# A change to a kernel

A Trainium2 kernel in Tile. Each change is traced through the code before it is run; then its result is given, and at the end why.

## The inputs

From the reference program:

~~~python
D_MODEL = 1024
BATCH = 1
SEQ = 512
DEPTH = 1
N_META = 16
GDN_HEADS = 8
GDN_DK = 128
GDN_DV = 128
CONV_WIDTH = 4
CHUNK = 64
ATT_HEADS = 8
ATT_KV_HEADS = 2
ATT_HD = 128
ATT_GROUP = ATT_HEADS // ATT_KV_HEADS
IDX_HEADS = 8
IDX_HD = 64
TOPK_MAX = 256
Q_BLOCK = 128
ROPE_THETA = 10000.0
D_FF = 4 * D_MODEL
EPS = 1e-6
GDN_QK_W = GDN_HEADS * GDN_DK
GDN_V_W = GDN_HEADS * GDN_DV
ATT_Q_W = ATT_HEADS * ATT_HD
ATT_KV_W = ATT_KV_HEADS * ATT_HD
SPLITS = (GDN_QK_W, GDN_QK_W, GDN_V_W, GDN_V_W, GDN_HEADS, GDN_HEADS,
          ATT_Q_W, ATT_KV_W, ATT_KV_W, IDX_HEADS * IDX_HD, IDX_HD, IDX_HEADS,
          D_MODEL, D_MODEL)
N_IN = sum(SPLITS)
kernel_name = "hybrid_gdn_dsa_gated_block"
_drawn_inputs = setup_inputs
def setup_inputs(seed: int = 0) -> dict:
    key = jax.random.key(seed)
    ks = jax.random.split(key, 20)
    f32 = jnp.float32
    def nrm(k, shape, scale):
        return jax.random.normal(k, shape, f32) * scale
    def gain(k, shape):
        return 1.0 + 0.02 * jax.random.normal(k, shape, f32)
    dt = jnp.exp(jax.random.uniform(ks[5], (DEPTH, GDN_HEADS), f32, math.log(1e-3), math.log(1e-1)))
    return {
        "x": jax.random.normal(ks[0], (BATCH, SEQ, D_MODEL), f32),
        "meta_tokens": nrm(ks[1], (N_META, D_MODEL), 1.0),
        "pre_mix_norm": gain(ks[2], (DEPTH, D_MODEL)),
        "w_in": nrm(ks[3], (DEPTH, D_MODEL, N_IN), D_MODEL ** -0.5),
        "conv_w": nrm(ks[4], (DEPTH, CONV_WIDTH, 2 * GDN_QK_W + GDN_V_W), CONV_WIDTH ** -0.5),
        "a_log": jnp.log(jax.random.uniform(ks[6], (DEPTH, GDN_HEADS), f32, 1.0, 16.0)),
        "dt_bias": jnp.log(jnp.expm1(dt)),
        "gdn_norm": gain(ks[7], (DEPTH, GDN_DV)),
        "w_branch_gdn": nrm(ks[8], (DEPTH, GDN_V_W, D_MODEL), GDN_V_W ** -0.5),
        "w_branch_dsa": nrm(ks[9], (DEPTH, ATT_Q_W, D_MODEL), ATT_Q_W ** -0.5),
        "w_out": nrm(ks[10], (DEPTH, D_MODEL, D_MODEL), D_MODEL ** -0.5),
        "post_mix_norm": gain(ks[11], (DEPTH, D_MODEL)),
        "pre_mlp_norm": gain(ks[12], (DEPTH, D_MODEL)),
        "w_up": nrm(ks[13], (DEPTH, D_MODEL, D_FF), D_MODEL ** -0.5),
        "w_down": nrm(ks[14], (DEPTH, D_FF, D_MODEL), D_FF ** -0.5),
        "post_mlp_norm": gain(ks[15], (DEPTH, D_MODEL)),
    }
def setup_inputs(seed=0):
    import zlib
    import numpy as np
    out = dict(_drawn_inputs(seed))
    spreads = {}
    factors = {'gdn_norm': 3.797, 'post_mix_norm': 3.79, 'pre_mlp_norm': 13.824, 'post_mlp_norm': 17.705}
    for name, (base, spread) in spreads.items():
        noise = np.random.default_rng([zlib.crc32(name.encode()), seed]).standard_normal(out[name].shape)
        drawn = base * np.exp(spread * noise) if base else spread * noise
        out[name] = __import__('jax').numpy.asarray(drawn.astype(out[name].dtype))
    for name, factor in factors.items():
        out[name] = (out[name] * factor).astype(out[name].dtype)
    return out
~~~

## The kernel

This version passes the check below. Parts that the changes do not touch are left out, as marked.

~~~python
import math
from contextlib import ExitStack
import numpy as np
import concourse.bass as bass
import concourse.tile as tile
from concourse import mybir
from concourse._compat import with_exitstack
F32 = mybir.dt.float32
F32R = mybir.dt.float32r
I32 = mybir.dt.int32
AF = mybir.ActivationFunctionType
ALU = mybir.AluOpType
AX = mybir.AxisListType
PSUM = bass.MemoryType.PSUM
DRAM = bass.MemoryType.DRAM
P = 128
D = 1024
KT = D // P
NM = 16
L = 512
T = NM + L
HT = T // 2
NH = 8
NT = L // P
DFF = 4096
EPS = 1e-6
BIG = 1e30
TOPK = 128
IDX_H = 8
IDX_D = 64
S4 = {"a": 4 * T, "b": 4 * L}
@with_exitstack
def hybrid_block(ctx: ExitStack, tc: tile.TileContext, io: dict, dbg=None):
    nc = tc.nc
    V, S, G, TE = nc.vector, nc.scalar, nc.gpsimd, nc.tensor
    def pool(name, bufs=1, stack=ctx, **kw):
        return stack.enter_context(tc.tile_pool(name=name, bufs=bufs, **kw))
    def f(ap):
        return ap.bitcast(F32)
    cst = pool("cst")
    wp = pool("wp")
    wk = pool("wk")
# ... lines 43 to 46 left out
    slots = pool("slots", stack=gctx)
    nctx = ExitStack()
    npool = pool("npool", stack=nctx, side="right")
    def ptile(name, p=None):
        return (p or pp).tile([P, 512], F32, tag="ps", name=name)
    def stile(name):
        return ptile(name, sp)
    def const(name, shape, dt=F32, tag=None):
        return cst.tile(shape, dt, tag=tag or name, name=name)
    ident = const("ident", [P, P])
    G.memset(ident, 0.0)
    G.affine_select(ident, ident, pattern=[[-1, P]], compare_op=ALU.not_equal, fill=1.0, base=0, channel_multiplier=1)
    tri1 = wk.tile([P, 2, P], F32, tag="tb", name="tri1", bufs=2)
# ... lines 60 to 73 left out
    def wload(src, n, name, spare=False):
        raw = wp.tile([P, 1024], F32, tag="raw", name=f"raw_{name}", bufs=2)
        nc.sync.dma_start(raw[:, :n], src)
        if spare:
            hi = wk.tile([P, 1024], F32R, tag="tb", name=f"hi_{name}", bufs=2)
            lo = cst.tile([P, 1024], F32R, tag="st", name=f"lo_{name}", bufs=2)
        else:
            hi, lo = (wp.tile([P, 1024], F32R, tag="hl", name=f"{x}_{name}", bufs=5) for x in ("hi", "lo"))
        S.copy(hi[:, :n], raw[:, :n])
        V.tensor_tensor(lo[:, :n], raw[:, :n], f(hi[:, :n]), ALU.subtract)
        return hi, lo
    def rsqrt(out, a, shape, tag):
        p, n = shape
        y, t, h = (wk.tile([P, 40], F32, tag=f"rs_{x}", name=f"{x}_{tag}")[:p, :n] for x in "yth")
# ... lines 88 to 97 left out
    def negabs(out, a):
        V.tensor_scalar(out.bitcast(I32), a.bitcast(I32), -(2**31), None, ALU.bitwise_or)
    def tokcols(t):
        return (0, NM) if t == 0 else (NM + (t - 1) * P, P)
    nhi = npool.tile([P, KT, T], F32R, name="nhi")
    nlo = npool.tile([P, KT, T], F32R, name="nlo")
    rb = const("rb", [P, T])
    sqs = wk.tile([P, T], F32, tag="ca", name="sqs", bufs=2)
    xr = slots.tile([P, KT, T], F32, tag="s1", name="xr")
    sq = [slots.tile([P, 4096], F32, tag=("s5", "s6")[x], name=f"sq{x}")[:, : 4 * T].rearrange("p (k t) -> p k t", t=T) for x in range(2)]
# ... lines 108 to 122 left out
    def token_scales():
# ... lines 124 to 133 left out
        def rows():
            pb, pc = stile("pb"), stile("pc")
            for t in range(5):
                c, n = tokcols(t)
                dg = wk.tile([P, P], F32, tag="cb", name=f"dg{t}", bufs=2)
                V.tensor_scalar(dg[:n, :n], ident[:n, :n], rn[:n, t : t + 1], None, ALU.mult)
                if t:
                    TE.matmul(pb[:, c - NM : c - NM + n], ones, dg, start=True, stop=True)
                else:
                    TE.matmul(pc[:, :n], ones[:n, :], dg[:n, :n], start=True, stop=True)
            S.copy(rb[:, :NM], pc[:, :NM])
            S.copy(rb[:, NM:], pb)
        return rn, rows
    marks, todo = [], []
    def later(keep=0, part=None):
        while len(todo) > keep:
            if part is None:
                todo.pop(0)()
            else:
                with tc.issue_after(marks[part].ins):
                    todo.pop(0)()
    def proj_a(w, name, moving=None, m=P, full=True):
        hi, lo = w
        mh, ml, base = moving if moving is not None else (nhi, nlo, 0 if full else NM)
        marks.clear()
        parts = [(ptile(f"pa_{name}_{i}"), c, HT) for i, c in enumerate((0, HT))] if full else [(ptile(f"pa_{name}"), 0, L)]
        for pt, c, n in parts:
            for k in range(KT):
                ws, ms = slice(k * m, (k + 1) * m), slice(base + c, base + c + n)
                TE.matmul(pt[:m, :n], hi[:, ws], mh[:, k, ms], start=(k == 0), stop=False)
                TE.matmul(pt[:m, :n], hi[:, ws], ml[:, k, ms], start=False, stop=False)
                mark = TE.matmul(pt[:m, :n], lo[:, ws], mh[:, k, ms], start=False, stop=(k == KT - 1))
                if k == KT - 1:
                    marks.append(mark)
        return parts
    misc = const("misc", [96, T])
    G.memset(misc[64:96, :], 0.0)
    for pt, c, n in proj_a(w_misc, "misc", m=88):
# ... lines 172 to 184 left out
    def small(name, n=5):
        return const(name, [P, n, NH])
# ... lines 187 to 224 left out
    gts = wk.tile([32, P + NM], F32, tag="cb", name="gts", bufs=2)
    V.tensor_copy(gts[:, 0:P], gtp[:32, 0:P])
    V.tensor_copy(gts[:NH, P : P + NM], gtp[:NH, P : P + NM])
    gcd = dr.tile([32, P], F32, name="gcd")
    gcdm = dr.tile([NH, NM], F32, name="gcdm")
    G.dma_start(gcd, gts[:, 0:P])
    G.dma_start(gcdm, gts[:NH, P : P + NM])
    E = slots.tile([P, 32, P], F32, tag="s2", name="E")
    for h in range(NH):
        G.dma_start(E[:, 4 * h : 4 * h + 4, :], gcd.rearrange("(o j h) c -> h o j c", o=1, h=NH)[h].broadcast_to([P, NT, P]))
    zsp = cst.tile([P, 1024], F32, tag="st", name="zsp", bufs=2)[:NM]
# ... lines 236 to 239 left out
    def decay_abs(h):
        e = E[:, 4 * h : 4 * h + 4, :]
        V.tensor_tensor(e, e, gc[:, 1:5, h : h + 1].to_broadcast([P, NT, P]), ALU.subtract)
        negabs(e, e)
# ... lines 244 to 246 left out
    def conv(g, c0, parts_of, out, name, wide=False):
        if wide:
            both = wk.tile([P, 2, T], F32, tag="tb", name=f"cb_{name}", bufs=2)
            cv, y = both[:, 0, :], both[:, 1, : T - c0]
        else:
            cv = wk.tile([P, T], F32, tag="cv", name=f"cv_{name}", bufs=2)
            y = wk.tile([P, T], F32, tag="y", name=f"cy_{name}", bufs=2)[:, : T - c0]
        for pt, c, n in parts_of:
# ... lines 255 to 263 left out
    kT = slots.tile([P, NH, T], F32, tag="s1", name="kT")
# ... lines 265 to 268 left out
    LD = 4 * (32 * P + 32)
    ld = [dr.tile([16, LD], F32, name=f"ld{x}") for x in range(2)]
    lam = slots.tile([P, 4096], F32, tag="s6", name="lam")
    lhs = slots.tile([P, 32, P], F32, tag="s3", name="lhs")
    lt = lam[:, 0:1024].rearrange("p (r s) -> p r s", s=32)
    XL = lam[:, 1024:3072].rearrange("p (i c) -> p i c", c=64)
    L1 = lam[:, 3072:4096].rearrange("p (i c) -> p i c", c=32)
    def keys(h):
        w = wload(io["w_k"][h], 1024, f"k{h}")
        parts = proj_a(w, f"k{h}")
        later(1, 0)
        sq = conv(8 + h, 0, parts, kT[:, h, :], f"k{h}", wide=h % 4 > 1)
        S.activation(sq, kT[:, h, :], AF.Square)
        todo.append(lambda: key_norms(h, sq))
    def key_norms(h, sq):
        ps = stile(f"kss{h}")
        for t in range(5):
            c, n = tokcols(t)
            TE.matmul(ps[:n, t : t + 1], sq[:, c : c + n], one, start=True, stop=True)
        x = h // 4
        S.copy(ssk[:, x, 1:5, h % 4], ps[:, 1:5])
        S.copy(ssk[:NM, x, 0, h % 4 : h % 4 + 1], ps[:NM, 0:1])
# ... lines 291 to 327 left out
    def products_lead():
        gpm = stile("gpm")
        for h in range(NH):
            TE.matmul(gpm[:NM, h * NM : (h + 1) * NM], kT[:, h, 0:NM], kT[:, h, 0:NM], start=True, stop=True)
        for h in range(NH):
            V.scalar_tensor_tensor(Lmm[:, h, :], gpm[:NM, h * NM : (h + 1) * NM], a1[:NM, 0, h : h + 1], Em[:, h, :], ALU.mult, ALU.mult)
    xd = dr.tile([2, 4, 16, 32, 32], F32, name="xd")
    yd = dr.tile([2, 4, 16, 32, 32], F32, name="yd")
    lm_ = dr.tile([NH, NM, NM], F32, name="lm_")
    ym_ = dr.tile([NH, NM, NM], F32, name="ym_")
    def substitute(nlane, n, lt, x, tmp):
        G.memset(x, 0.0)
        G.memset(x.rearrange("p a b -> p (a b)")[:, 0 : n * n : n + 1], 1.0)
        for s in range(n - 1):
            a, b = n - 1 - s, s + 1
            tv = tmp[:, : a * b].rearrange("p (a b) -> p a b", b=b)
            V.tensor_tensor(tv, lt[:, s + 1 :, s : s + 1].to_broadcast([nlane, a, b]), x[:, s : s + 1, :b].to_broadcast([nlane, a, b]), ALU.mult)
            V.tensor_tensor(x[:, s + 1 :, :b], x[:, s + 1 :, :b], tv, ALU.subtract)
            yield
        V.tensor_copy(tmp.rearrange("p (a b) -> p a b", b=n), x.rearrange("p a b -> p b a"))
    Ym = const("Ym", [NM, NH, NM])
    Y = [slots.tile([P, S4[x]], F32, tag=f"s4{x}", name=f"Y{x}")[:, :2048].rearrange("p (i c) -> p i c", c=P) for x in "ab"]
    def inverse():
        lx, ltmp = (wk.tile([P, 1024], F32, tag="tb", name=f"sub{x}", bufs=2) for x in range(2))
# ... lines 352 to 375 left out
    def advance(n):
        for _ in range(n):
            next(inv, None)
    vb = slots.tile([P, 32, P], F32, tag="s5", name="vb")
    vbm = cst.tile([NM, NH, P], F32, tag="st", name="vbm", bufs=2)
    for h in range(NH):
        w = wload(io["w_v"][h], 1024, f"v{h}")
        parts = proj_a(w, f"v{h}")
# ... lines 384 to 391 left out
        def value_rows(h=h, vT=vT):
            ps, pm = stile(f"vtp{h}"), stile(f"vtm{h}")
            for j in range(NT):
                TE.transpose(ps[:, j * P : (j + 1) * P], vT[:, NM + j * P : NM + (j + 1) * P], ident)
            TE.transpose(pm[:NM, 0:P], vT[:, 0:NM], ident)
            for j in range(NT):
                S.mul(vb[:, 4 * h + j, :], ps[:, j * P : (j + 1) * P], a2[:, 1 + j, h : h + 1])
            S.mul(vbm[:, h, :], pm[:NM, 0:P], a2[:NM, 0, h : h + 1])
        todo.append(value_rows)
    qT = slots.tile([P, NH, L], F32, tag="s3", name="qT")
# ... lines 402 to 405 left out
        parts = proj_a(w, f"q{h}")
# ... lines 407 to 409 left out
        def scores(h=h, q=q, sq=sq):
            ps = stile(f"qss{h}")
            for j in range(NT):
                TE.matmul(ps[:, j : j + 1], sq[:, j * P : (j + 1) * P], one, start=True, stop=True)
            S.copy(ssq[:, :, h], ps[:, 0:NT])
            pa = stile(f"qk{h}")
            for j in range(NT):
                c = j * P
                TE.matmul(pa[:, c : c + P], kT[:, h, NM + c : NM + c + P], q[:, c : c + P], start=True, stop=True)
            e = E[:, 4 * h : 4 * h + 4, :]
            V.tensor_tensor(e, pa.rearrange("p (j c) -> p j c", c=P), e, ALU.mult)
# ... lines 421 to 428 left out
    V.scalar_tensor_tensor(rqq, rq, 1.0 / P, rq, ALU.mult, ALU.mult)
    def rows_part(pt, pairs, lhs, t, cs, first=True, last=True):
        for i, (c, (hi, lo)) in enumerate(pairs):
            for kk in range(2):
                lh, ll = lhs(2 * c + kk, t)
                whi, wlo = (a.rearrange("p (k d) -> p k d", k=2)[:, kk, cs] for a in (hi, lo))
                beg, end = first and i + kk == 0, last and i == len(pairs) - 1 and kk == 1
                TE.matmul(pt, lh, whi, start=beg, stop=False)
                TE.matmul(pt, lh, wlo, start=False, stop=False)
                TE.matmul(pt, ll, whi, start=False, stop=end)
    def proj_half(src, name, lhs, evac):
        pts = [stile(f"{name}{t}") for t in range(4)]
        for c in range(4):
            w = wload(src[c], 1024, f"{name}{c}")
            for t in range(NT):
                rows_part(pts[t], [(c, w)], lhs, t, slice(0, 512), c == 0, c == 3)
        for t in range(NT):
            evac(pts[t], t)
    def proj_rows(src, name, lhs, evac, done, more=lambda t: None, tail=0):
        proj_half(src[0], f"{name}a", lhs, lambda pt, t: evac(pt, t, 0, 512, 0))
        ws = [(c, wload(src[1, c], 1024, f"{name}b{c}", spare=c < 2)) for c in range(4)]
# ... lines 450 to 462 left out
    zn = slots.tile([P, NT, D], F32, tag="s6", name="zn")
    def z_products():
        for hf in range(4):
            ws = [wload(io["w_z"][hf, c], 1024, f"z{hf}{c}") for c in range(2)]
            for t in range(NT):
# ... lines 468 to 476 left out
                zg = wk.tile([P, T], F32, tag=("y", "cv")[t % 2], name=f"zg{hf}{t}", bufs=2)[:, :256]
# ... lines 478 to 485 left out
    def fill(n):
        nonlocal filled
        for _ in range(n):
            filled = next(zgen, filled)
    def behind():
        return tc.issue_after(filled.ins) if filled is not None else ExitStack()
    fill(4)
    Mt = wk.tile([P, 1024], F32, tag="tb", name="Mt", bufs=2)
    for half in range(2):
        pm, py = stile(f"pm{half}"), stile(f"py{half}")
# ... lines 496 to 516 left out
    for qd in range(4):
        pm, py = stile(f"pm2{qd}"), stile(f"py2{qd}")
        M2 = wk.tile([64, 512], F32, tag="tb", name=f"M2{qd}", bufs=2)
# ... lines 520 to 525 left out
        with behind():
            for i in range(8):
                e = qd * 8 + i
                TE.matmul(py[:64, 64 * i : 64 * i + 64], XL[0:64, e, :], M2[:, 64 * i : 64 * i + 64], start=True, stop=True)
        fill(0)
        S.mul(Y[qd // 2][0:64, qd % 2 * 8 : qd % 2 * 8 + 8, 64:128], py[:64, :].rearrange("p (a b) -> p a b", b=64), -1.0)
    fill(99)
    def ktok(cols, n, col, h0, name):
        ps = stile(f"ktp{name}")
        for i in range(4):
            TE.transpose(ps[:n, i * P : (i + 1) * P], kT[:, h0 + i, cols], ident)
        kt = wk.tile([P, 512], F32, tag="cc", name=f"kt{name}", bufs=2)[:n].rearrange("p (a b) -> p a b", b=P)
        V.tensor_tensor(kt, ps[:n].rearrange("p (a b) -> p a b", b=P), kts[:n, col, h0 : h0 + 4].rearrange("p (a o) -> p a o", o=1).to_broadcast([n, 4, P]), ALU.mult)
        return kt
    def hs(i):
        return slice(i * P, (i + 1) * P)
    def recurrence():
        st = cst.tile([P, NH, P], F32, tag="st", name="st_m", bufs=2)
        grp = (0, 4)
        kt = [ktok(slice(0, NM), NM, 0, h0, f"m{h0}") for h0 in grp]
        for a, h0 in enumerate(grp):
            pw, pu = stile(f"pwm{h0}"), stile(f"pum{h0}")
            for i in range(4):
                TE.matmul(pw[:NM, hs(i)], Ym[:, h0 + i, :], vbm[:, h0 + i, :], start=True, stop=True)
            wsb = wk.tile([P, 512], F32, tag="cb", name=f"wm{h0}", bufs=2)[:NM]
            S.copy(wsb, pw[:NM, :])
            for i in range(4):
                TE.matmul(pu[:, hs(i)], kt[a][:, i, :], wsb[:, hs(i)], start=True, stop=True)
            S.copy(st[:, h0 : h0 + 4, :].rearrange("p a b -> p (a b)"), pu)
        for j in range(NT):
            last = j == NT - 1
            c = slice(NM + j * P, NM + (j + 1) * P)
            st2 = None if last else cst.tile([P, NH, P], F32, tag="st", name=f"st_{j}", bufs=2)
            sso = wk.tile([P, NH], F32, tag="sso", name=f"sso{j}", bufs=2)
            osb = wk.tile([P, NH, P], F32, tag="tb", name=f"osb{j}", bufs=2)
            pk, R, pw, wsb, kt = {}, {}, {}, {}, {}
            for h0 in grp:
                pk[h0] = stile(f"pk{j}{h0}")
                for i in range(4):
                    TE.matmul(pk[h0][:, hs(i)], kT[:, h0 + i, c], st[:, h0 + i, :], start=True, stop=True)
            for h0 in grp:
                R[h0] = wk.tile([P, 512], F32, tag="ca", name=f"R{j}{h0}", bufs=2)
                for i in range(4):
                    h = h0 + i
                    V.scalar_tensor_tensor(R[h0][:, hs(i)], pk[h0][:, hs(i)], a3[:, 1 + j, h : h + 1], vb[:, 4 * h + j, :], ALU.mult, ALU.add)
            for h0 in grp:
                pq = stile(f"pq{j}{h0}")
                for i in range(4):
                    TE.matmul(pq[:, hs(i)], qT[:, h0 + i, j * P : (j + 1) * P], st[:, h0 + i, :], start=True, stop=True)
                for i in range(4):
                    S.mul(osb[:, h0 + i, :], pq[:, hs(i)], egc[:, 1 + j, h0 + i : h0 + i + 1])
            for h0 in grp:
                pw[h0] = stile(f"pw{j}{h0}")
                for i in range(4):
                    TE.matmul(pw[h0][:, hs(i)], Y[h0 // 4][:, 4 * i + j, :], R[h0][:, hs(i)], start=True, stop=True)
                wsb[h0] = wk.tile([P, 512], F32, tag="cb", name=f"w{j}{h0}", bufs=2)
                S.copy(wsb[h0], pw[h0])
            if not last:
                kt = [ktok(c, P, 1 + j, h0, f"{j}{h0}") for h0 in grp]
                for a, h0 in enumerate(grp):
                    pu = stile(f"pu{j}{h0}")
                    for i in range(4):
                        TE.matmul(pu[:, hs(i)], kt[a][:, i, :], wsb[h0][:, hs(i)], start=True, stop=True)
                    for i in range(4):
                        h = h0 + i
                        V.scalar_tensor_tensor(st2[:, h, :], st[:, h, :], egl[:, 1 + j, h : h + 1], pu[:, hs(i)], ALU.mult, ALU.add)
            for h0 in grp:
                po = stile(f"po{j}{h0}")
                for i in range(4):
                    TE.matmul(po[:, hs(i)], E[:, 4 * (h0 + i) + j, :], wsb[h0][:, hs(i)], start=True, stop=True)
                o = osb[:, h0 : h0 + 4, :].rearrange("p a b -> p (a b)")
                V.tensor_tensor(o, po, o, ALU.add)
                sq = R[h0]
                S.activation(sq, o, AF.Square)
                V.tensor_reduce(sso[:, h0 : h0 + 4], sq.rearrange("p (a b) -> p a b", b=P), AX.X, ALU.add)
            st = st2
            V.tensor_tensor(sso, sso, rqq[:, j, :], ALU.mult)
            V.tensor_scalar(sso, sso, EPS, None, ALU.add)
            ro = wk.tile([P, NH], F32, tag="ro", name=f"ro{j}", bufs=2)
            rsqrt(ro, sso, (P, 8), f"o{j}")
            V.tensor_tensor(ro, ro, rq[:, j, :], ALU.mult)
            for h in range(NH):
                z = zn[:, j, hs(h)]
                V.scalar_tensor_tensor(z, osb[:, h, :], ro[:, h : h + 1], z, ALU.mult, ALU.mult)
    with tc.high_priority(offset=600):
        recurrence()
    if dbg:
        dbg("y", zn)
    def split(hi, lo, src):
        S.copy(hi, src)
        V.tensor_tensor(lo, src, f(hi), ALU.subtract)
    def rope_tables(name):
        tb = wk.tile([P, 2, T], F32, tag="tb", name=f"tb_{name}", bufs=2)
        nc.sync.dma_start(tb, io[name])
        for i in range(2):
            V.tensor_tensor(tb[:, i, :], tb[:, i, :], rb, ALU.mult)
        return tb
    def rope(parts, tb, half, base, out, name, np_=P):
        for pt, c, n in parts:
            u = wk.tile([P, T], F32, tag="y", name=f"ru_{name}{c}", bufs=2)
            b = base + c
            for s in range(0, np_, half):
                d = s ^ half
                S.copy(u[d : d + half, :n], pt[s : s + half, :n])
            V.tensor_tensor(u[:np_, :n], u[:np_, :n], tb[:np_, 1, b : b + n], ALU.mult)
            o = out[:np_, c : c + n]
            V.tensor_tensor(o, pt[:np_, :n], tb[:np_, 0, b : b + n], ALU.mult)
            V.tensor_tensor(o, o, u[:np_, :n], ALU.add)
    tbi = rope_tables("rope_i")
    ik = cst.tile([P, 2, T], F32R, tag="st", name="ik", bufs=2)
    ikr = wk.tile([P, T], F32, tag="cv", name="ikr", bufs=2)
    rope([(misc, 0, T)], tbi, 32, 0, ikr, "ik", np_=64)
    for o in (0, 64):
        S.copy(ik[o : o + 64, 0, :], ikr[:64, :])
    for o in (0, 64):
        V.tensor_tensor(ik[o : o + 64, 1, :], ikr[:64, :], f(ik[0:64, 0, :]), ALU.subtract)
    iq = slots.tile([P, 8, L], F32R, tag="s3", name="iq")
    def index_queries(m):
        w = wload(io["w_iq"][m], 1024, f"iq{m}")
        r = wk.tile([P, T], F32, tag="cv", name=f"iqr{m}", bufs=2)[:, :L]
        rope(proj_a(w, f"iq{m}", full=False), tbi, 32, NM, r, f"iq{m}")
        for x in range(2):
            a, b = slice(64 * x, 64 * x + 64), slice(64 - 64 * x, 128 - 64 * x)
            S.copy(iq[a, 2 * m + x, :], r[a])
            V.tensor_tensor(iq[b, 2 * m + x, :], r[a], f(iq[a, 2 * m + x, :]), ALU.subtract)
    wi = small("wi", NT)
    V.tensor_scalar(wi, sc[:, 1:5, 16:24], float(IDX_H * IDX_D) ** -0.5, None, ALU.mult)
    nks = [NM + (i + 1) * P for i in range(NT)]
    offs = [sum(nks[:i]) for i in range(NT)]
    ak = slots.tile([P, S4["a"]], F32R, tag="s4a", name="ak").rearrange("p (x g t) -> p x g t", x=2, g=2)
    mask = slots.tile([P, S4["b"]], F32, tag="s4b", name="mask")[:, : sum(nks)]
    def index_scores(i):
        nk = nks[i]
        parts = [(0, nk)] if nk <= 512 else [(0, nk // 2), (nk // 2, nk // 2)]
        acc = mask[:, offs[i] : offs[i] + nk]
        for h in range(IDX_H):
            rows = slice(64 * (h % 2), 64 * (h % 2) + 64)
            qs = slice(i * P, (i + 1) * P)
            r = wk.tile([P, T], F32, tag="ca", name=f"ir{i}{h}", bufs=2)[:, :nk]
            for o, n in parts:
                ps = stile(f"is{i}{h}{o}")
                TE.matmul(ps[:, :n], iq[:, h, qs], ik[:, 0, o : o + n], start=True, stop=False)
                TE.matmul(ps[:, :n], iq[rows, h, qs], ik[rows, 1, o : o + n], start=False, stop=True)
                S.activation(r[:, o : o + n], ps[:, :n], AF.Relu)
            if h == 0:
                V.tensor_scalar(acc, r, wi[:, i, 0:1], None, ALU.mult)
            else:
                V.scalar_tensor_tensor(acc, r, wi[:, i, h : h + 1], acc, ALU.mult, ALU.add)
        if dbg:
            dbg(f"acc{i}", acc)
        tail = acc[:, nk - P : nk]
        G.affine_select(tail, tail, pattern=[[-1, P]], compare_op=ALU.is_ge, fill=-BIG, base=0, channel_multiplier=1)
    def gate(wname, m, out):
        w = wload(io[wname][m], 1024, f"{wname}{m}")
        ((pt, _, _),) = proj_a(w, f"{wname}{m}", full=False)
        V.tensor_tensor(out, pt, rb[:, NM:], ALU.mult)
        S.activation(out, out, AF.Tanh, scale=0.5)
    yhi = slots.tile([P, NH, L], F32R, tag="s1", name="yhi")
    ylo = slots.tile([P, NH, L], F32R, tag="s2", name="ylo")
    mg = slots.tile([P, KT, L], F32, tag="s5", name="mg")
    def gdn_rows():
        for h in range(NH):
            ps = stile(f"yt{h}")
            for j in range(NT):
                TE.transpose(ps[:, j * P : (j + 1) * P], zn[:, j, h * P : (h + 1) * P], ident)
            split(yhi[:, h, :], ylo[:, h, :], ps)
    def gate_a(m):
        gate("w_ga", m, mg[:, m, :])
    def branch_a(m):
        w = wload(io["w_bg"][m], 1024, f"bg{m}")
        ((pt, _, _),) = proj_a(w, f"bg{m}", moving=(yhi, ylo, 0), full=False)
        V.scalar_tensor_tensor(mg[:, m, :], mg[:, m, :], 1.0, pt, ALU.add, ALU.mult)
    steps = {"q": index_queries, "s": index_scores, "a": gate_a, "b": branch_a, "Y": lambda _: gdn_rows()}
    for x in (
        "q0 q1 q2 q3 Y s0 s1 a0 b0 s2 a1 b1 a2 b2 s3 a3 b3 a4 b4 a5 b5 a6 b6 a7 b7"
    ).split():
        steps[x[0]](int(x[1:] or 0))
    if dbg:
        dbg("mg", mg)
    tba = rope_tables("rope_a")
    av = [cst.tile([P, 5, 256], F32R, tag="st", name=f"av{x}", bufs=2) for x in range(2)]
    V.memset(misc, 0.0)
    S.copy(av[0][0:96, 4, :], misc[:, 0:256])
    for g in range(2):
        w = wload(io["w_ak"][g], 1024, f"ak{g}")
        r = wk.tile([P, T], F32, tag="cv", name=f"akr{g}", bufs=2)
        rope(proj_a(w, f"ak{g}"), tba, 64, 0, r, f"ak{g}")
        split(ak[:, 0, g, :], ak[:, 1, g, :], r)
    for g in range(2):
        w = wload(io["w_av"][g], 1024, f"av{g}")
        vT = wk.tile([P, T], F32, tag="cv", name=f"avT{g}", bufs=2)
        for pt, c, n in proj_a(w, f"av{g}"):
            V.tensor_tensor(vT[:, c : c + n], pt[:, :n], rb[:, c : c + n], ALU.mult)
        ps, pm = stile(f"avp{g}"), stile(f"avm{g}")
        for t in range(4):
            TE.transpose(ps[:, t * P : (t + 1) * P], vT[:, NM + t * P : NM + (t + 1) * P], ident)
        TE.transpose(pm[:NM, 0:P], vT[:, 0:NM], ident)
        gs = slice(g * P, (g + 1) * P)
        split(av[0][:, 0:4, gs], av[1][:, 0:4, gs], ps.rearrange("p (a b) -> p a b", b=P))
        S.copy(av[0][0:NM, 4, gs], pm[:NM, 0:P])
        S.copy(av[0][32 : 32 + NM, 4, gs], pm[:NM, 0:P])
        V.tensor_tensor(av[0][64 : 64 + NM, 4, gs], pm[:NM, 0:P], f(av[0][0:NM, 4, gs]), ALU.subtract)
    aq = []
    def queries(g, r_):
        if r_ == 0:
            aq.append(slots.tile([P, 2, 4, L], F32R, tag=("s6", "s3")[g], name=f"aq{g}"))
        a = aq[g]
        w = wload(io["w_aq"][4 * g + r_], 1024, f"aq{g}{r_}")
        r = wk.tile([P, T], F32, tag="cv", name=f"aqr{g}{r_}", bufs=2)[:, :L]
        rope(proj_a(w, f"aq{g}{r_}", full=False), tba, 64, NM, r, f"aq{g}{r_}")
        split(a[:, 0, r_, :], a[:, 1, r_, :], r)
    for r_ in range(4):
        queries(0, r_)
    for i in range(NT):
        nk = nks[i]
        mk = mask[:, offs[i] : offs[i] + nk]
        m8 = wk.tile([P, 8], F32, tag="m8", name=f"m8{i}", bufs=2)
        if i == 0:
            rev = wk.tile([P, 512], F32, tag="cc", name="rev", bufs=2)[:, :nk]
            V.tensor_scalar(rev, mk[:, ::-1], -1.0, None, ALU.mult)
            for _ in range((nk - TOPK) // 8):
                V.max(m8, rev)
                V.match_replace(rev, m8, rev, -3.0e38)
            V.tensor_scalar(rev, rev, -3.0e38, -BIG, ALU.is_equal, ALU.mult)
            head = rev[:, 0:P]
            G.affine_select(head, head, pattern=[[1, P]], compare_op=ALU.is_ge, fill=-BIG, base=1 - P, channel_multiplier=1)
            V.tensor_copy(mk, rev[:, ::-1])
        else:
            for _ in range(TOPK // 8):
                V.max(m8, mk)
                V.match_replace(mk, m8, mk, -3.0e38)
            V.tensor_scalar(mk, mk, -3.0e38, -BIG, ALU.not_equal, ALU.mult)
    if dbg:
        dbg("mask", mask)
    lms = slots.tile([P, 2, 4, T], F32, tag="s1", name="lms")
    scale = float(P) ** -0.5
    def softmax(g, i):
        nk = nks[i]
        parts = [(0, nk)] if nk <= 512 else [(0, nk // 2), (nk // 2, nk // 2)]
        qs = slice(i * P, (i + 1) * P)
        a = aq[g]
        lm = lms[:, i % 2, :, :nk]
        mx = wk.tile([P, 3, 4], F32, tag="mx", name=f"mx{i}{g}", bufs=2)
        for r_ in range(4):
            init = -3.0e38
            for pi, (o, n) in enumerate(parts):
                ps = stile(f"as{i}{g}{r_}{o}")
                TE.matmul(ps[:, :n], a[:, 0, r_, qs], ak[:, 0, g, o : o + n], start=True, stop=False)
                TE.matmul(ps[:, :n], a[:, 0, r_, qs], ak[:, 1, g, o : o + n], start=False, stop=False)
                TE.matmul(ps[:, :n], a[:, 1, r_, qs], ak[:, 0, g, o : o + n], start=False, stop=True)
                m_ = mx[:, pi, r_ : r_ + 1]
                V.tensor_tensor_reduce(
                    out=lm[:, r_, o : o + n], in0=ps[:, :n], in1=mask[:, offs[i] + o : offs[i] + o + n],
                    scale=1.0, scalar=init, op0=ALU.add, op1=ALU.max, accum_out=m_,
                )
                init = m_
        nm, sm, rs = (wk.tile([P, 4], F32, tag=x, name=f"{x}{i}{g}", bufs=2) for x in ("nm", "sm", "rs"))
        V.tensor_scalar(nm, mx[:, len(parts) - 1, :], -scale, None, ALU.mult)
        for r_ in range(4):
            S.activation(lm[:, r_, :], lm[:, r_, :], AF.Exp, bias=nm[:, r_ : r_ + 1], scale=scale, accum_out=sm[:, r_ : r_ + 1])
        V.reciprocal(rs, sm)
        for r_ in range(4):
            V.tensor_scalar(lm[:, r_, :], lm[:, r_, :], rs[:, r_ : r_ + 1], None, ALU.mult)
        return lm
    def values(g, i, lm):
        a, nk = aq[g], nks[i]
        qs = slice(i * P, (i + 1) * P)
        po = stile(f"ao{i}{g}")
        for t in range(i + 2):
            c, n = (NM + t * P, P) if t <= i else (0, NM)
            ps = stile(f"apt{i}{g}{t}")
            for r_ in range(4):
                TE.transpose(ps[:n, r_ * P : (r_ + 1) * P], lm[:, r_, c : c + n], ident)
            if n == NM:
                pm = pm3[i % 2]
                S.copy(pm[0:NM], ps[:NM])
                S.copy(pm[64 : 64 + NM], ps[:NM])
                V.tensor_tensor(pm[32 : 32 + NM], ps[:NM], f(pm[0:NM]), ALU.subtract)
                TE.matmul(po, av[0][0:96, 4, g * P : (g + 1) * P], pm, start=False, stop=True)
                continue
            ph = wk.tile([P, 512], F32R, tag="ca", name=f"ph{i}{g}{t}", bufs=2)
            pl = wk.tile([P, 512], F32R, tag="cb", name=f"pl{i}{g}{t}", bufs=2)
            split(ph[:n], pl[:n], ps[:n])
            vh, vl = (av[x][:n, t, g * P : (g + 1) * P] for x in range(2))
            TE.matmul(po, vh, ph[:n], start=(t == 0), stop=False)
            TE.matmul(po, vh, pl[:n], start=False, stop=False)
            TE.matmul(po, vl, ph[:n], start=False, stop=False)
        split(a[:, 0, :, qs], a[:, 1, :, qs], po.rearrange("p (a b) -> p a b", b=P))
    pm3 = [wk.tile([P, 512], F32R, tag="cc", name=f"pm3{x}", bufs=2)[0:96, :] for x in range(2)]
    for x in range(2):
        S.copy(pm3[x], misc[:, 0:512])
    sgb = slots.tile([P, KT, L], F32, tag="s2", name="sgb")
    dense = [lambda r_=r_: queries(1, r_) for r_ in range(4)] + [lambda m=m: gate("w_gb", m, sgb[:, m, :]) for m in range(KT)]
    pend = None
    for n in range(2 * NT):
        for _ in range((2,0,1,1,2,1,1,1)[n]):
            dense.pop(0)()
        g, i = n // NT, n % NT
        lm = softmax(g, i)
        if pend is not None:
            values(*pend)
        pend = (g, i, lm)
    values(*pend)
    for x in dense:
        x()
    nctx.close()
    mctx = ExitStack()
    mp = pool("mp", stack=mctx, side="right", reuse_waits="tile")
    if dbg:
        for g in range(2):
            dbg(f"o{g}", aq[g])
    mhi = slots.tile([P, KT, L], F32R, tag="s1", name="mhi")
    mlo_ = [slots.tile([P, S4[x]], F32R, tag=f"s4{x}", name=f"mlo{x}")[:, :2048].rearrange("p (k t) -> p k t", t=L) for x in "ab"]
    mlo = [mlo_[k // 4][:, k % 4, :] for k in range(KT)]
    for m in range(KT):
        w = wload(io["w_bd"][m], 1024, f"bd{m}")
        hi, lo = w
        pt = ptile(f"bd{m}")
        for k in range(KT):
            oh, ol = (aq[k // 4][:, x, k % 4, :] for x in range(2))
            ws = slice(k * P, (k + 1) * P)
            TE.matmul(pt, hi[:, ws], oh, start=(k == 0), stop=False)
            TE.matmul(pt, hi[:, ws], ol, start=False, stop=False)
            TE.matmul(pt, lo[:, ws], oh, start=False, stop=(k == KT - 1))
        tm = wk.tile([P, T], F32, tag="y", name=f"tm{m}", bufs=2)[:, :L]
        V.scalar_tensor_tensor(tm, sgb[:, m, :], 1.0, pt, ALU.add, ALU.mult)
        V.tensor_tensor(tm, tm, mg[:, m, :], ALU.add)
        split(mhi[:, m, :], mlo[m], tm)
    h2 = slots.tile([P, NT, D], F32, tag="s3", name="h2")
    n2h = mp.tile([P, KT, L], F32R, name="n2h")
    n2l = mp.tile([P, KT, L], F32R, name="n2l")
    gx = slots.tile([P, 4, D], F32, tag="s5", name="gx")
    gpost = gx[:, 0, :]
    G.dma_start(gpost, io["post_mix_norm"].broadcast_to([P, D]))
    gmT = const("gmT", [P, KT])
    G.dma_start(gmT, io["pre_mlpT"])
    rmlp = const("rmlp", [P, NT])
    rmd = const("rmd", [P, NT])
    xs = slots.tile([P, NT, D], F32, tag="s6", name="xs")
    nc.sync.dma_start(xs, io["x"].rearrange("(t p) d -> p t d", p=P))
    ss2 = const("ss2", [P, NT, 4])
    last_n2 = None
    def rms(out, a, t, sc_, name):
        v = wk.tile([P, 1], F32, tag="rv", name=f"rv_{name}", bufs=2)
        if a.shape[-1] > 1:
            V.reduce_sum(v, a, axis=AX.X)
            a = v
        V.tensor_scalar(v, a, sc_, EPS, ALU.mult, ALU.add)
        rsqrt(out, v, (P, 1), name)
    def mix_done(t, n):
        r1 = wk.tile([P, 1], F32, tag="r1", name=f"r1{t}", bufs=2)
        rms(r1, ss2[:, t, :n], t, 0.25 / D, f"mix{t}")
        V.tensor_scalar(r1, r1, 0.5, None, ALU.mult)
        for b in range(2):
            x = slice(512 * b, 512 * b + 512)
            V.scalar_tensor_tensor(h2[:, t, x], h2[:, t, x], r1, xs[:, t, x], ALU.mult, ALU.add)
    def mix_more(t):
        nonlocal last_n2
        ts = slice(t * P, (t + 1) * P)
        for b in range(2):
            ps = stile(f"n2t{t}{b}")
            for k in range(4):
                kk = 4 * b + k
                TE.transpose(ps[:, k * P : (k + 1) * P], h2[:, t, kk * P : (kk + 1) * P], ident)
            for k in range(4):
                kk = 4 * b + k
                last_n2 = S.activation(n2h[:, kk, ts], ps[:, k * P : (k + 1) * P], AF.Copy, scale=gmT[:, kk : kk + 1])
                V.scalar_tensor_tensor(n2l[:, kk, ts], ps[:, k * P : (k + 1) * P], gmT[:, kk : kk + 1], f(n2h[:, kk, ts]), ALU.mult, ALU.subtract)
    def mlp_scale(t):
        s1 = wk.tile([P, 1], F32, tag="s1", name=f"s1{t}", bufs=2)
        S.activation(gx[:, 2 + t % 2, :], h2[:, t, :], AF.Square, accum_out=s1)
        rms(rmlp[:, t : t + 1], s1, t, 1.0 / D, f"n2{t}")
        V.tensor_tensor(rmlp[:, t : t + 1], rmlp[:, t : t + 1], rmlp[:, t : t + 1], ALU.mult)
        V.tensor_scalar(rmd[:, t : t + 1], rmlp[:, t : t + 1], rmlp[:, t : t + 1], 1.0 / D, ALU.mult, ALU.mult)
    def o_evac(pt, t, c0, n, i):
        cs = slice(c0, c0 + n)
        V.tensor_tensor(h2[:, t, cs], pt, gpost[:, cs], ALU.mult)
        jk = wk.tile([P, T], F32, tag="ca", name=f"jk{i}{t}", bufs=2)[:, :n]
        S.activation(jk, pt, AF.Square, accum_out=ss2[:, t, i : i + 1])
    proj_rows(io["w_out"], "o", lambda k, t: (mhi[:, k, t * P : (t + 1) * P], mlo[k][:, t * P : (t + 1) * P]), o_evac, mix_done, mix_more)
    if dbg:
        dbg("h2", h2); dbg("n2h", n2h)
    with tc.issue_after(last_n2.ins):
        for t in range(NT):
            mlp_scale(t)
    gfin = [wk.tile([P, 512], F32, tag="cc", name=f"gfin{x}", bufs=2) for x in range(2)]
    for x in range(2):
        G.dma_start(gfin[x], io["post_mlp_norm"][:, 512 * x : 512 * x + 512].broadcast_to([P, 512]))
    acc_ = [slots.tile([P, S4[x]], F32, tag=f"s4{x}", name=f"macc{x}")[:, :2048].rearrange("p (t d) -> p t d", d=D) for x in "ab"]
    acc = [acc_[t // 2][:, t % 2, :] for t in range(NT)]
    ss3 = const("ss3", [P, NT, 4])
    NG = DFF // 1024
    us = {}
    def up_tile(g, i, w, c0, n):
        uh, ul = us[g]
        nm = f"up{g}{i}{c0}"
        hi, lo = w
        pt = ptile(nm)[:, :n]
        ms = slice(c0, c0 + n)
        for k in range(KT):
            ws = slice(k * P, (k + 1) * P)
            TE.matmul(pt, hi[:, ws], n2h[:, k, ms], start=(k == 0), stop=False)
            TE.matmul(pt, hi[:, ws], n2l[:, k, ms], start=False, stop=False)
            TE.matmul(pt, lo[:, ws], n2h[:, k, ms], start=False, stop=(k == KT - 1))
        r = wk.tile([P, T], F32, tag="cv", name=f"r{nm}", bufs=2)[:, :n]
        S.activation(r, pt, AF.Relu)
        u = wk.tile([P, T], F32, tag="y", name=f"u{nm}", bufs=2)[:, :n]
        V.tensor_tensor(u, r, r, ALU.mult)
        split(uh[:, i, ms], ul[:, i, ms], u)
    def up(g):
        uh = slots.tile([P, 8, L], F32R, tag=("s2", "s6")[g % 2], name=f"uh{g}")
        ul = slots.tile([P, 8, L], F32R, tag=("s1", "s5")[g % 2], name=f"ul{g}")
        us[g] = (uh, ul)
        first = 4 if g == 0 else 0
        ws = [wload(io["w_up"][8 * g + i], 1024, f"up{g}{i}", spare=i % 2 == 1) for i in range(first)]
        for c0 in (0, 256):
            for i in range(first):
                up_tile(g, i, ws[i], c0, 256)
        for i in range(first, 8):
            up_tile(g, i, wload(io["w_up"][8 * g + i], 1024, f"up{g}{i}"), 0, L)
    def down(g):
        uh, ul = us[g]
        last = g == NG - 1
        def d_evac(pt, t, c0, n, i):
            cs = slice(c0, c0 + n)
            a = acc[t][:, cs]
            if g == 0:
                S.copy(a, pt)
            else:
                V.tensor_tensor(a, a, pt, ALU.add)
            if last:
                jk = wk.tile([P, T], F32, tag="ca", name=f"jd{i}{t}", bufs=2)[:, :n]
                if c0 + n == D and t == NT - 1:
                    V.tensor_tensor_reduce(out=jk, in0=a, in1=a, scale=1.0, scalar=0.0, op0=ALU.mult, op1=ALU.add, accum_out=ss3[:, t, i : i + 1])
                else:
                    S.activation(jk, a, AF.Square, accum_out=ss3[:, t, i : i + 1])
                G.tensor_tensor(a, a, gfin[c0 // 512][:, c0 % 512 : c0 % 512 + n], ALU.mult)
        def out(t, n):
            r3 = wk.tile([P, 1], F32, tag="r1", name=f"r3{t}", bufs=2)
            rms(r3, ss3[:, t, :n], t, rmd[:, t : t + 1], f"fin{t}")
            V.tensor_tensor(r3, r3, rmlp[:, t : t + 1], ALU.mult)
            for x in (slice(0, 512), slice(512, 1024)) if t < NT - 1 else (slice(0, 512), slice(512, 768), slice(768, 1024)):
                o = acc[t][:, x]
                V.scalar_tensor_tensor(o, o, r3, h2[:, t, x], ALU.mult, ALU.add)
                nc.sync.dma_start(io["out"][t * P : (t + 1) * P, x], o)
        def lhs(k, t):
            return uh[:, k, t * P : (t + 1) * P], ul[:, k, t * P : (t + 1) * P]
        if last:
            proj_rows(io["w_down"][g], f"d{g}", lhs, d_evac, out, tail=1)
        else:
            for hf in range(2):
                proj_half(io["w_down"][g][hf], f"d{g}{hf}", lhs, lambda pt, t: d_evac(pt, t, 512 * hf, 512, 0))
    up(0)
    for g in range(NG):
# ... lines 980 to 984 left out
def layout(x, meta_tokens, pre_mix_norm, w_in, conv_w, a_log, dt_bias, gdn_norm, w_branch_gdn, w_branch_dsa, w_out,
           post_mix_norm, pre_mlp_norm, w_up, w_down, post_mlp_norm):
    def cols(w, c0, n, width=P):
        k = w.shape[0] // P
        a = np.asarray(w)[:, c0 : c0 + n * width].reshape(k, P, n, width)
        return a.transpose(2, 1, 0, 3).reshape(n, P, k * width)
    w = np.asarray(w_in)[0]
    h = np.concatenate([np.asarray(meta_tokens), np.asarray(x)[0]], axis=0)
    o = {
        "hT": h.T.reshape(KT, P, T).transpose(1, 0, 2),
        "x": np.asarray(x)[0],
        "preT": np.asarray(pre_mix_norm)[0].reshape(KT, P).T,
        "convT": np.asarray(conv_w)[0].reshape(4, 24, P).transpose(2, 1, 0),
        "a_log": a_log, "dt_bias": dt_bias,
# ... lines 999 to 1001 left out
    def quarters(w):
        a = np.asarray(w).reshape(2, 4, P, 4, 256)
        return a.transpose(3, 0, 2, 1, 4).reshape(4, 2, P, 1024)
    def rows(w):
        a = np.asarray(w).reshape(-1, 4, 2, P, 2, 512)
        return a.transpose(0, 4, 1, 3, 2, 5).reshape(-1, 2, 4, P, 1024)
    def table(dim):
        e = (-(np.arange(0, dim, 2, dtype=np.float32)) / np.float32(dim)).astype(np.float64)
        inv = (10000.0**e).astype(np.float32)
        ang = np.arange(T, dtype=np.float32)[None, :] * inv[:, None]
        c, s = np.cos(ang), np.sin(ang)
        r = P // dim
        return np.stack([np.tile(np.concatenate([c, c]), (r, 1)), np.tile(np.concatenate([-s, s]), (r, 1))], axis=1).astype(np.float32)
    o.update({
        "rope_a": table(128), "rope_i": table(64),
        "gdn_norm": gdn_norm, "post_mix_norm": post_mix_norm, "pre_mlpT": np.asarray(pre_mlp_norm)[0].reshape(KT, P).T, "post_mlp_norm": post_mlp_norm,
        "w_z": quarters(w[:, 3072:4096]), "w_aq": cols(w, 4112, 8), "w_ak": cols(w, 5136, 2), "w_av": cols(w, 5392, 2),
        "w_iq": cols(w, 5648, 4), "w_ga": cols(w, 6232, 8), "w_gb": cols(w, 7256, 8),
        "w_bg": cols(np.asarray(w_branch_gdn)[0], 0, 8), "w_bd": cols(np.asarray(w_branch_dsa)[0], 0, 8),
        "w_out": rows(np.asarray(w_out)[0])[0], "w_up": cols(np.asarray(w_up)[0], 0, 32),
        "w_down": rows(np.asarray(w_down)[0]),
    })
    return {k: np.ascontiguousarray(v) for k, v in o.items()}
OUT = "out"
def kernel(**inputs):
    import concourse.bacc as bacc
    from concourse.bass_utils import run_bass_kernel_spmd
    arrays = layout(**inputs)
    nc = bacc.Bacc("TRN2", target_bir_lowering=False, num_devices=1)
    io = {k: nc.dram_tensor(k, a.shape, mybir.dt.from_np(a.dtype), kind="ExternalInput").ap() for k, a in arrays.items()}
    io[OUT] = nc.dram_tensor(OUT, (L, D), F32, kind="ExternalOutput").ap()
    with tile.TileContext(nc) as tc:
        hybrid_block(tc, io)
    r = run_bass_kernel_spmd(nc, [arrays], core_ids=[0])
    return r.results[0][OUT].reshape(1, L, D)
~~~

## The check

Each version is built for the chip and then run in the instruction-level simulator with its race detector on. The run must end, and the outputs must be finite and agree with the reference within bounds. A version can fail by a data race, a semaphore race, a deadlock, NaN or inf, wrong values, a read of memory that it has not written, or a refusal by the build. The simulator fills memory that was never written with NaN and refuses most reads of bytes that still belong to an earlier tile. Tile gives a tile its slot at its first write; tiles of one tag take their slots in the order in which the code first writes them, while other ready work may be reordered; a deadlock over slots is found when the kernel is built. The race detector takes semaphore waits and drains, with what follows from them, as order. Queue order serves between TensorE's matmuls and transposes, except in the row-tile case below; on another engine it does not order a compute instruction's write after an earlier compute instruction's read, whatever the distance. It also counts as data races, when nothing orders them, two engines on one PSUM bank and 32-partition quadrant, reads included; two matmuls from different row tiles of one tiling mode into one bank and quadrant; and two Pool instructions in which different Q7 cores both read or both write the same 16 partitions, the cores being counted from each operand's start partition. A wait on an engine's compute instruction covers its earlier compute instructions. Most reads of SBUF or PSUM bytes last written under another tensor's name are refused, padding included.

## Change 1, to the kernel above

~~~diff
--- before.py
+++ after.py
@@ -729,10 +729,12 @@
     def queries(g, r_):
         if r_ == 0:
             aq.append(slots.tile([P, 2, 4, L], F32R, tag=("s6", "s3")[g], name=f"aq{g}"))
+        w = wload(io["w_aq"][4 * g + r_], 1024, f"aq{g}{r_}")
+        query_done(g, r_, proj_a(w, f"aq{g}{r_}", full=False))
+    def query_done(g, r_, parts):
         a = aq[g]
-        w = wload(io["w_aq"][4 * g + r_], 1024, f"aq{g}{r_}")
         r = wk.tile([P, T], F32, tag="cv", name=f"aqr{g}{r_}", bufs=2)[:, :L]
-        rope(proj_a(w, f"aq{g}{r_}", full=False), tba, 64, NM, r, f"aq{g}{r_}")
+        rope(parts, tba, 64, NM, r, f"aq{g}{r_}")
         split(a[:, 0, r_, :], a[:, 1, r_, :], r)
     for r_ in range(4):
         queries(0, r_)
@@ -759,6 +761,36 @@
         dbg("mask", mask)
     lms = slots.tile([P, 2, 4, T], F32, tag="s1", name="lms")
     scale = float(P) ** -0.5
+    pm3 = [wk.tile([P, 512], F32R, tag="cc", name=f"pm3{x}", bufs=2)[0:96, :] for x in range(2)]
+    for x in range(2):
+        S.copy(pm3[x], misc[:, 0:512])
+    sgb = slots.tile([P, KT, L], F32, tag="s2", name="sgb")
+    aq.append(slots.tile([P, 2, 4, L], F32R, tag="s3", name="aq1"))
+    def dense_products():
+        for x in range(12):
+            src = io["w_aq"][4 + x] if x < 4 else io["w_gb"][x - 4]
+            hi, lo = wload(src, 1024, f"dense{x}")
+            pt = ptile(f"pa_dense{x}")
+            for k in range(KT):
+                ws = slice(k * P, (k + 1) * P)
+                TE.matmul(pt, hi[:, ws], nhi[:, k, NM:], start=(k == 0), stop=False)
+                TE.matmul(pt, hi[:, ws], nlo[:, k, NM:], start=False, stop=False)
+                mm = TE.matmul(pt, lo[:, ws], nhi[:, k, NM:], start=False, stop=(k == KT - 1))
+                if k % 2 == 2 - 1 and k < KT - 1:
+                    yield mm
+            if x < 4:
+                query_done(1, x, [(pt, 0, L)])
+            else:
+                s_ = sgb[:, x - 4, :]
+                V.tensor_tensor(s_, pt, rb[:, NM:], ALU.mult)
+                S.activation(s_, s_, AF.Tanh, scale=0.5)
+            yield mm
+    dense, passed = dense_products(), None
+    def dense_piece():
+        nonlocal passed
+        passed = next(dense, passed)
+    def after_piece():
+        return tc.issue_after(passed.ins) if passed is not None else ExitStack()
     def softmax(g, i):
         nk = nks[i]
         parts = [(0, nk)] if nk <= 512 else [(0, nk // 2), (nk // 2, nk // 2)]
@@ -767,18 +799,21 @@
         lm = lms[:, i % 2, :, :nk]
         mx = wk.tile([P, 3, 4], F32, tag="mx", name=f"mx{i}{g}", bufs=2)
         for r_ in range(4):
-            init = -3.0e38
-            for pi, (o, n) in enumerate(parts):
-                ps = stile(f"as{i}{g}{r_}{o}")
-                TE.matmul(ps[:, :n], a[:, 0, r_, qs], ak[:, 0, g, o : o + n], start=True, stop=False)
-                TE.matmul(ps[:, :n], a[:, 0, r_, qs], ak[:, 1, g, o : o + n], start=False, stop=False)
-                TE.matmul(ps[:, :n], a[:, 1, r_, qs], ak[:, 0, g, o : o + n], start=False, stop=True)
-                m_ = mx[:, pi, r_ : r_ + 1]
-                V.tensor_tensor_reduce(
-                    out=lm[:, r_, o : o + n], in0=ps[:, :n], in1=mask[:, offs[i] + o : offs[i] + o + n],
-                    scale=1.0, scalar=init, op0=ALU.add, op1=ALU.max, accum_out=m_,
-                )
-                init = m_
+            with after_piece():
+                init = -3.0e38
+                for pi, (o, n) in enumerate(parts):
+                    ps = stile(f"as{i}{g}{r_}{o}")
+                    TE.matmul(ps[:, :n], a[:, 0, r_, qs], ak[:, 0, g, o : o + n], start=True, stop=False)
+                    TE.matmul(ps[:, :n], a[:, 0, r_, qs], ak[:, 1, g, o : o + n], start=False, stop=False)
+                    TE.matmul(ps[:, :n], a[:, 1, r_, qs], ak[:, 0, g, o : o + n], start=False, stop=True)
+                    m_ = mx[:, pi, r_ : r_ + 1]
+                    V.tensor_tensor_reduce(
+                        out=lm[:, r_, o : o + n], in0=ps[:, :n], in1=mask[:, offs[i] + o : offs[i] + o + n],
+                        scale=1.0, scalar=init, op0=ALU.add, op1=ALU.max, accum_out=m_,
+                    )
+                    init = m_
+            if r_ in (3,):
+                dense_piece()
         nm, sm, rs = (wk.tile([P, 4], F32, tag=x, name=f"{x}{i}{g}", bufs=2) for x in ("nm", "sm", "rs"))
         V.tensor_scalar(nm, mx[:, len(parts) - 1, :], -scale, None, ALU.mult)
         for r_ in range(4):
@@ -787,47 +822,57 @@
         for r_ in range(4):
             V.tensor_scalar(lm[:, r_, :], lm[:, r_, :], rs[:, r_ : r_ + 1], None, ALU.mult)
         return lm
+    def weigh(g, po, t, ph, pl):
+        gs = slice(g * P, (g + 1) * P)
+        if pl is None:
+            TE.matmul(po, av[0][0:96, 4, gs], ph, start=False, stop=True)
+        else:
+            TE.matmul(po, av[0][:, t, gs], ph, start=(t == 0), stop=False)
+            TE.matmul(po, av[0][:, t, gs], pl, start=False, stop=False)
+            TE.matmul(po, av[1][:, t, gs], ph, start=False, stop=False)
     def values(g, i, lm):
         a, nk = aq[g], nks[i]
         qs = slice(i * P, (i + 1) * P)
         po = stile(f"ao{i}{g}")
+        held = []
         for t in range(i + 2):
             c, n = (NM + t * P, P) if t <= i else (0, NM)
             ps = stile(f"apt{i}{g}{t}")
-            for r_ in range(4):
-                TE.transpose(ps[:n, r_ * P : (r_ + 1) * P], lm[:, r_, c : c + n], ident)
+            with after_piece():
+                for r_ in range(4):
+                    TE.transpose(ps[:n, r_ * P : (r_ + 1) * P], lm[:, r_, c : c + n], ident)
+                if len(held) == 2:
+                    weigh(g, po, *held.pop(0))
+            dense_piece()
             if n == NM:
                 pm = pm3[i % 2]
                 S.copy(pm[0:NM], ps[:NM])
                 S.copy(pm[64 : 64 + NM], ps[:NM])
                 V.tensor_tensor(pm[32 : 32 + NM], ps[:NM], f(pm[0:NM]), ALU.subtract)
-                TE.matmul(po, av[0][0:96, 4, g * P : (g + 1) * P], pm, start=False, stop=True)
-                continue
-            ph = wk.tile([P, 512], F32R, tag="ca", name=f"ph{i}{g}{t}", bufs=2)
-            pl = wk.tile([P, 512], F32R, tag="cb", name=f"pl{i}{g}{t}", bufs=2)
-            split(ph[:n], pl[:n], ps[:n])
-            vh, vl = (av[x][:n, t, g * P : (g + 1) * P] for x in range(2))
-            TE.matmul(po, vh, ph[:n], start=(t == 0), stop=False)
-            TE.matmul(po, vh, pl[:n], start=False, stop=False)
-            TE.matmul(po, vl, ph[:n], start=False, stop=False)
+                held.append((t, pm, None))
+            else:
+                ph = wk.tile([P, 512], F32R, tag="ca", name=f"ph{i}{g}{t}", bufs=2)
+                pl = wk.tile([P, 512], F32R, tag="cb", name=f"pl{i}{g}{t}", bufs=2)
+                split(ph, pl, ps)
+                held.append((t, ph, pl))
+        while held:
+            with after_piece():
+                weigh(g, po, *held.pop(0))
+            if len(held) and 0:
+                dense_piece()
         split(a[:, 0, :, qs], a[:, 1, :, qs], po.rearrange("p (a b) -> p a b", b=P))
-    pm3 = [wk.tile([P, 512], F32R, tag="cc", name=f"pm3{x}", bufs=2)[0:96, :] for x in range(2)]
-    for x in range(2):
-        S.copy(pm3[x], misc[:, 0:512])
-    sgb = slots.tile([P, KT, L], F32, tag="s2", name="sgb")
-    dense = [lambda r_=r_: queries(1, r_) for r_ in range(4)] + [lambda m=m: gate("w_gb", m, sgb[:, m, :]) for m in range(KT)]
+    for _ in range(4):
+        dense_piece()
     pend = None
     for n in range(2 * NT):
-        for _ in range((2,0,1,1,2,1,1,1)[n]):
-            dense.pop(0)()
         g, i = n // NT, n % NT
         lm = softmax(g, i)
         if pend is not None:
             values(*pend)
         pend = (g, i, lm)
     values(*pend)
-    for x in dense:
-        x()
+    for _ in dense:
+        pass
     nctx.close()
     mctx = ExitStack()
     mp = pool("mp", stack=mctx, side="right", reuse_waits="tile")
~~~

### Trace

1. The hunks in order.
- Hunk 1 splits `queries` into a load and projection plus `query_done(g, r_, parts)`. It touches tags "cv", "y" and `aq[g]`.
- Hunk 2 moves `pm3` (tag "cc"), its `S.copy` from `misc`, and `sgb` (tag "s2") above `softmax`. It appends `aq1` (tag "s3") at once and adds the generator `dense_products`: 12 projections, tags "raw" and "hl", PSUM pool `pp`, reading `nhi`/`nlo`, writing `aq[1]` or `sgb`.
- Hunk 3 wraps the score matmuls in `after_piece()` and calls `dense_piece()` after `r_ == 3`.
- Hunk 4 adds `weigh`, delays it by two trips through `held` (tags "ca", "cb", `pm3`, PSUM `po` and `ps` in pool `sp`), calls `dense_piece()` per trip, drops the fixed schedule, and adds four opening pieces.

2. Pieces per projection. `k % 2 == 2 - 1 and k < KT - 1` yields at k = 1, 3, 5. The last `yield mm` follows k = 6, 7 and the evacuation. That makes four pieces per x and 48 in all. The evacuation of x is traced during piece 4(x+1). So `query_done(1, x, ...)` is traced in pieces 4, 8, 12 and 16 for x = 0, 1, 2, 3.

3. Piece count along the main loop. `softmax` takes one piece, at `r_ == 3` after that head's matmuls. `values(g, i)` takes i + 2, one per t. The tail loop takes none, since `if len(held) and 0` is false.
- Opening `for _ in range(4)`: pieces 1 to 4, so head 0 of `aq[1]` is written.
- n = 0: `softmax(0,0)` takes piece 5. `pend` is None.
- n = 1: `softmax(0,1)` takes 6, `values(0,0)` takes 7 and 8, so head 1 is written.
- n = 2: `softmax(0,2)` takes 9, `values(0,1)` takes 10 to 12, so head 2 is written.
- n = 3: `softmax(0,3)` takes 13, `values(0,2)` takes 14 to 17, so head 3 is written in piece 16.
- n = 4: `softmax(1,0)` begins with 17 pieces traced.

4. Does `softmax(1,0)` read a head of `aq1` before it is written? It reads `a[:, 0, r_, qs]` and `a[:, 1, r_, qs]` for r_ = 0..3, qs = 0:128. `split(a[:, 0, r_, :], a[:, 1, r_, :], r)` in `query_done` writes all 512 columns of both halves, the last head at piece 16, which is below 17. All four heads are traced as written first.

5. The rest of the count. n = 4: 18, then `values(0,3)` 19 to 23. n = 5: 24, then 25 and 26. n = 6: 27, then 28 to 30. n = 7: 31, then 32 to 35. The final `values(1,3)`: 36 to 40. `for _ in dense: pass` traces 41 to 48 before `nctx.close()`, so every read of `nhi`/`nlo` precedes the pool's close. `sgb[:, x - 4, :]` gets m = 0..7, all before the `w_bd` loop reads it.

6. Could a late `query_done` overwrite attention output held in `aq1`? The first output write there is the `split` closing `values(1,0)` at n = 5, after piece 26. The last query write is in piece 16, which comes earlier.

7. The list `aq`. `queries(0, 0)` appends `aq0` at index 0, and the new line appends `aq1` at index 1. `queries(1, ·)` is no longer called, so there is no third append. Tag "s3" last held `iq`, whose last readers are the `index_scores` matmuls, all traced earlier and independent of `aq1`. The first write in piece 4 can take the slot.

8. Do the "ca" and "cb" slots (bufs=2) deadlock under the delay? Run `values(g,3)`, t = 0..4.
- t = 0: held is empty, ph0/pl0 written.
- t = 1: ph1/pl1 written, both slots live.
- t = 2: `len(held) == 2`, so `weigh(t=0)` is traced before `split(ph, pl, ps)` writes ph2, and slot 0 is freed.
- t = 3: `weigh(t=1)` precedes ph3.
- t = 4: `weigh(t=2)`, then `pm3` is filled.
- The tail runs `weigh(t=3)` and `weigh(meta)`.
At most two tiles per tag are live, and each release is traced before the write that needs it. The dense pieces in between use "cv", "y", "raw" and "hl", not "ca" or "cb".

9. Accumulation in `po`. `held.pop(0)` keeps the order t = 0, 1, …, meta. For i = 0 the tail does t = 0 then meta. `start=(t == 0)` sits on the first matmul issued, and only `pl is None` carries `stop=True`. The meta entry has t = i + 1, which is unused in that branch. The Trainium skill, PSUM — Partial Sum Buffer, states that matmuls start and complete in program order and that a first-flagged matmul clears bits only in its own bank. The dense `pt` and the transposed `ps` are separate live tiles in other banks, so the interleaved groups leave `po` and `pt` intact.

10. PSUM slots. `pt` from `pp` stays open over four pieces, but only one dense `pt` is open in trace order, and `softmax` and `values` use `sp` alone. In `sp`, `po` takes its slot at `weigh(t=0)`. Each `ps` is released by its `split`, which waits on "ca"/"cb" slots freed as in step 8, or by its copies, which wait on the earlier `weigh` that reads the same `pm3` rows. With `po` live, ps_t is written before ps_{t+1} is needed and its readers depend on nothing later. The pool sizes are in lines 43 to 46, which are left out. `proj_half` holds four `stile` tiles at once, so `sp` has at least four slots, against a need of two.

11. Do the `issue_after` edges form a cycle? `passed` is always a matmul already traced, so every edge points backward in trace order. The edges apply only on TensorE. `passed` is set by the four opening pieces before the first `after_piece()`. Each dense matmul needs `hi`/`lo` ("hl", bufs=5, two per x), whose slots are released by the matmuls of earlier projections, which are traced earlier.

12. The moved `pm3` fill. `S.copy(pm3[x], misc[:, 0:512])` follows `V.memset(misc, 0.0)` and writes rows 0:96 under the name `pm3{x}`. The second "cc" slot waits on `rev`, whose last reader `V.tensor_copy(mk, rev[:, ::-1])` is traced earlier. Rows 0:16, 32:48 and 64:80 are rewritten per call. The rewrite in a later `values` of the same parity is traced after the tail `weigh` that reads them, and Tile records that write-after-read.

13. Operands. `nhi[:, k, NM:]` is columns 16:528, 512 wide, matching `ms` of `proj_a(full=False)`. `split(ph, pl, ps)` covers 128 partitions, and `ps[:n]` with n = 128 is fully written by four transposes. `av[x][:, t, gs]` for t ≤ 3 is written by the `split` into `[:, 0:4, gs]`. The gate lines multiply by `rb[:, NM:]` and apply Tanh at 0.5, which is the formula of `gate`. Each VectorE op has one PSUM input. Both readers of a `ps` in `split` are chained through `f(hi)`.

14. Weighing. No fault follows from the printed lines. The riskiest new access is `softmax(1,0)` reading head 3 of `aq1`, closed by `query_done(1, x, [(pt, 0, L)])` in piece 16, one piece before that call. Next is the slot pressure on "ca"/"cb", closed by `if len(held) == 2: weigh(...)` ahead of the `split`. The version is expected to pass, with a slot deadlock from scheduler reordering as the residual risk.

Verdict before the run: it passes the check (chance of passing: 85 in 100).

### Result

The version passed the check.

## Why change 1 passed

A near version read memory that it had not written, or went out of bounds:

~~~text
RuntimeError: Attempt to read data for sbuf tensor aq1_5357 (id: 459) accessed memory that's potentially conflicting with
  - iq_3788 (line 642, id: 299)
~~~

From that version to this one:

~~~diff
--- before.py
+++ after.py
@@ -835,5 +835,5 @@
         qs = slice(i * P, (i + 1) * P)
         po = stile(f"ao{i}{g}")
-        held = None
+        held = []
         for t in range(i + 2):
             c, n = (NM + t * P, P) if t <= i else (0, NM)
@@ -842,6 +842,6 @@
                 for r_ in range(4):
                     TE.transpose(ps[:n, r_ * P : (r_ + 1) * P], lm[:, r_, c : c + n], ident)
-                if held is not None:
-                    weigh(g, po, *held)
+                if len(held) == 2:
+                    weigh(g, po, *held.pop(0))
             dense_piece()
             if n == NM:
@@ -850,13 +850,18 @@
                 S.copy(pm[64 : 64 + NM], ps[:NM])
                 V.tensor_tensor(pm[32 : 32 + NM], ps[:NM], f(pm[0:NM]), ALU.subtract)
-                held = t, pm, None
+                held.append((t, pm, None))
             else:
                 ph = wk.tile([P, 512], F32R, tag="ca", name=f"ph{i}{g}{t}", bufs=2)
                 pl = wk.tile([P, 512], F32R, tag="cb", name=f"pl{i}{g}{t}", bufs=2)
                 split(ph, pl, ps)
-                held = t, ph, pl
-        with after_piece():
-            weigh(g, po, *held)
+                held.append((t, ph, pl))
+        while held:
+            with after_piece():
+                weigh(g, po, *held.pop(0))
+            if len(held) and 0:
+                dense_piece()
         split(a[:, 0, :, qs], a[:, 1, :, qs], po.rearrange("p (a b) -> p a b", b=P))
+    for _ in range(4):
+        dense_piece()
     pend = None
     for n in range(2 * NT):
~~~

The tight place is the read of `aq1` in `softmax(1, 0)`. `aq1` takes tag "s3", last held by `iq`, and `dense_products` fills one head per four pieces: `query_done(1, x, [(pt, 0, L)])` is traced in pieces 4, 8, 12 and 16.

The four trips g = 0 supply 1 + 3 + 4 + 5 = 13 pieces. The opening `for _ in range(4): dense_piece()` raises that to 17, so head 3 is written before `a[:, 0, r_, qs]` is read with `r_` = 3.

The near version lacks that loop. It reaches `softmax(1, 0)` with 13 pieces traced, so heads 0 to 2 are written and head 3 is not: the single piece of `softmax` comes after the `r_ == 3` matmuls. Those bytes were last written under `iq`, and the message names `aq1_5357` against `iq_3788`. The message gives no instruction; the reader is likely the first score matmul with `r_` = 3.

The rule comes from the check and the message: most reads of bytes last written under another tensor's name are refused, this one among them. Tile orders a read after writes traced before it, not after later ones. In the base kernel the schedule `(2,0,1,1,2,1,1,1)` ran all four `queries(1, r_)` by n = 3. The near version on a chip is not run.

The trace in hindsight. Steps 3 and 4 decided it: 4 + 13 = 17 pieces before `softmax(1,0)`, with head 3 written in piece 16. Step 10 rested on left-out lines for the sizes of `pp` and `sp` and inferred four slots from `proj_half`. The result settles the residual doubt of step 14: the build found no slot deadlock over "ca", "cb", "cc" or the PSUM pools.

To carry over. When a producer is turned into a generator advanced piece by piece from other loops, count the pieces traced before each first consumer and check that the piece holding the write comes before the read. This matters most where the tile reuses a slot that still holds another tensor's bytes.
